# A change to a kernel

A Trainium2 kernel in Tile. Each change is traced through the code before it is run; then its result is given, and at the end why.

## The inputs

From the reference program:

~~~python
D_MODEL = 1024
BATCH = 1
SEQ = 512
DEPTH = 1
D_RNN = D_MODEL
RNN_HEADS = 8
RNN_HEAD_DIM = D_RNN // RNN_HEADS
RNN_CONV_WIDTH = 4
RGLRU_C = 8.0
D_CONV = D_MODEL
CONF_KERNEL = 31
D_FF = ((8 * D_MODEL // 3 + 127) // 128) * 128
N_BRANCH = 2
N_SUBLAYER = 3
FFN_RES_WEIGHT = 0.5
DEEPNORM_ALPHA = (2.0 * DEPTH) ** 0.25
DEEPNORM_BETA = (8.0 * DEPTH) ** -0.25
LN_EPS = 1e-5
IN_SPLITS = (D_RNN, 2 * D_RNN, 2 * D_RNN + 2 * D_CONV, 2 * D_RNN + 2 * D_CONV + D_MODEL)
D_IN = 2 * D_RNN + 2 * D_CONV + N_BRANCH * D_MODEL
kernel_name = "hybrid_rglru_conformer_deepnorm_adaln"
_first_inputs = setup_inputs
_narrow_inputs = setup_inputs
~~~

The reference program's inputs, by name, type and shape:

~~~text
x: float32 [1, 512, 1024]
c: float32 [1, 1024]
ada_w: float32 [1024, 9216]
ada_b: float32 [9216]
ffn1_w_gate: float32 [1024, 2816]
ffn1_w_up: float32 [1024, 2816]
ffn1_w_down: float32 [2816, 1024]
ln1_g: float32 [1024]
ln1_b: float32 [1024]
w_in: float32 [1024, 6144]
rnn_conv_w: float32 [4, 1024]
rnn_conv_b: float32 [1024]
rglru_w_r: float32 [8, 128, 128]
rglru_b_r: float32 [1024]
rglru_w_i: float32 [8, 128, 128]
rglru_b_i: float32 [1024]
rglru_lambda: float32 [1024]
rnn_w_proj: float32 [1024, 1024]
conf_dw_w: float32 [31, 1024]
conf_dw_b: float32 [1024]
conf_ln_g: float32 [1024]
conf_ln_b: float32 [1024]
conf_w_proj: float32 [1024, 1024]
mix_w_out: float32 [1024, 1024]
ln2_g: float32 [1024]
ln2_b: float32 [1024]
ffn2_w_gate: float32 [1024, 2816]
ffn2_w_up: float32 [1024, 2816]
ffn2_w_down: float32 [2816, 1024]
ln3_g: float32 [1024]
ln3_b: float32 [1024]
~~~

## The kernel

This version passes the check below. Parts that the changes do not touch are left out, as marked.

~~~python
from contextlib import ExitStack
import numpy as np
import concourse.bacc as bacc
import concourse.bass as bass
import concourse.tile as tile
from concourse import mybir
from concourse.bass_utils import run_bass_kernel_spmd
F32 = mybir.dt.float32
F32R = mybir.dt.float32r
AF = mybir.ActivationFunctionType
ALU = mybir.AluOpType
P = 128
T = 512
HT = 256
D = 1024
KC = D // P
ALPHA = 2.0 ** 0.25
EPS = 1e-5
NTAP = 31
PARTS = [(0, 8), (8, 6), (14, 8)]
NPAIR = 14
NSPLIT = 6
TAP = 0.66
LC_MEAN, LC_SUMS = 7, 2
HALVES = (slice(0, HT), slice(HT, T))
FULL = slice(0, T)
_VECS = [
    ("ada_b", 9), ("ln1_g", 1), ("ln1_b", 1), ("rnn_conv_w", 4), ("rnn_conv_b", 1),
    ("rglru_b_r", 1), ("rglru_b_i", 1), ("rglru_lambda", 1),
    ("conf_dw_w", NTAP), ("conf_dw_b", 1), ("conf_ln_g", 1), ("conf_ln_b", 1),
    ("ln2_g", 1), ("ln2_b", 1), ("ln3_g", 1), ("ln3_b", 1),
]
_OFF = {}
_n = 0
for _name, _rows in _VECS:
    _OFF[_name] = _n
    _n += _rows * KC
NFIRST = _OFF["ln1_g"]
IDENT0 = _n
NPRM = _n + P
SH1, SC1, G1, SH2, SC2, G2, SH3, SC3, G3 = range(9)
ADA = [(m, k) for m in (G1, SC2, SH2, G2, SC3, SH3, G3) for k in range(KC)]
STRASSEN = (1024, 1024, 1024, 512)
HI_AHEAD, LO_AHEAD = 4, 3
class Body:
    def __init__(self, ctx, tc, d, stream):
        self.tc, self.nc, self.d = tc, tc.nc, d
        nc = self.nc
        pool = lambda name, bufs, **kw: ctx.enter_context(tc.tile_pool(name=name, bufs=bufs, **kw))
        self.const = pool("const", 1)
        self.pairs = pool("pairs", NPAIR)
        self.rawp = pool("raw", 2)
        self.hip = pool("whi", NSPLIT)
        self.lop = pool("wlo", NSPLIT)
        self.tiny = pool("tiny", 2)
        psum = bass.MemoryType.PSUM
        self.mmp = pool("mm", 6, space=psum)
        self.stp = pool("st", 2, space=psum)
        c = lambda name, shape, dt=F32: self.const.tile(shape, dt, name=name)
        self.sc = self.pair("silu_c")
        self.row = self.pair("row")[0:1]
        nc.sync.dma_start(out=self.row, in_=d["c"].rearrange("p (a b) -> p a b", a=2))
        self.prm = c("prm", [P, NPRM])
        self.ident = self.prm[:, IDENT0 : IDENT0 + P]
        self.ones = c("ones", [P, P])
        nc.vector.memset(self.ones, 1.0)
        self.inv_d = c("inv_d", [P, P])
        nc.vector.memset(self.inv_d, 1.0 / D)
        self.inv_2c = c("inv_2c", [P, P], F32R)
# ... lines 70 to 76 left out
        self.U = c("Uh", [P, KC, T], F32R), c("Ul", [P, KC, T], F32R)
        self.H = c("Hh", [P, KC, T], F32R), c("Hl", [P, KC, T], F32R)
        self.slabs = stream
        self.units = [(s, o, n) for s, (_, widths) in enumerate(stream) for o, n in _offsets(widths)]
        self.raws, self.his, self.los = [], [], []
        self.sums = {}
        self.cur = 0
        self.time = 0
        self.due = {}
        self.back = []
        self.budget = 0.0
        self.credit = 0.0
        self.lo_engine = nc.vector
        self.quick = []
        self.waiting, self.active = [], []
        self.active_from, self.last_step, self.steps = {}, {}, 0
        self.done, self.after, self.ending = [], {}, {}
        self.CV = [None] * 4
    def vec(self, name, row=0):
        o = _OFF[name] + row * KC
        return self.prm[:, o : o + KC]
    def col(self, name, k, row=0):
        o = _OFF[name] + row * KC + k
        return self.prm[:, o : o + 1]
    def modv(self, j):
        return self.mod[:, j * KC : (j + 1) * KC]
    def new_drv(self):
        i = self.ndrv
        self.ndrv += 1
        return self.drv[:, i * KC : (i + 1) * KC]
    def pair(self, name):
        return self.pairs.tile([P, 2, T], F32, tag="p", name=name)
    def bank(self, name):
        return self.mmp.tile([P, T], F32, tag="mm", name=name)
    def stat(self, name):
        return self.stp.tile([P, T], F32, tag="st", name=name)
    def hi(self, out, src):
        self.nc.scalar.copy(out=out, in_=src)
    def lo(self, out, src, hi, engine=None):
        (engine or self.nc.vector).tensor_tensor(out=out, in0=src, in1=hi.bitcast(F32), op=ALU.subtract)
    def defer(self, slots, fn):
        self.due.setdefault(self.time + slots, []).append(fn)
    def slot(self):
        self.time += 1
        for fn in self.due.pop(self.time, ()):
            fn()
        self.hi_to(self.cur + HI_AHEAD)
        self.lo_to(self.cur + LO_AHEAD)
        if self.is_strassen(self.cur + HI_AHEAD + 1):
            self.source(self.cur + HI_AHEAD + 1)
        self.checkpoint()
    def checkpoint(self):
        quick, self.quick = self.quick, []
        for n, fn in quick:
            if n:
                self.quick.append((n - 1, fn))
            else:
                fn()
        self.background()
    def later(self, cost, fn):
        self.back.append((cost, fn))
    def until(self, condition):
        self.back.append((None, condition))
    def background(self):
        self.credit = min(self.credit, 0.0) + self.budget / 2
        while self.credit > 0 and self.conv_step():
            pass
        if self.waiting or self.active:
            return
        while self.back and self.credit > 0:
            cost, fn = self.back[0]
            if cost is None and not fn():
                return
            self.back.pop(0)
            if cost is not None:
                self.credit -= cost
                fn()
    def drain(self):
        while self.back or self.due or self.waiting or self.active or self.quick:
            self.budget = 1e9
            self.checkpoint()
            self.time += 1
            for fn in self.due.pop(self.time, ()):
                fn()
        self.budget = 0.0
    def load_to(self, s):
        while len(self.raws) <= min(s, len(self.slabs) - 1):
            j = len(self.raws)
            src, widths = self.slabs[j]
            raw = self.rawp.tile([P, 2048], F32, tag="raw", name=f"raw{j}")
            if widths is STRASSEN:
                self.nc.sync.dma_start(out=raw, in_=src)
                self.sums[j] = [None, None]
            else:
                self.nc.sync.dma_start(out=raw[:, : sum(widths)], in_=src)
            self.raws.append(raw)
    def is_strassen(self, i):
        return i < len(self.units) and self.slabs[self.units[i][0]][1] is STRASSEN
    def sums_to(self, s, half):
        self.load_to(s)
        v = self.nc.vector
        a11, a12, a21, a22 = (self.raws[s][:, q * T : (q + 1) * T] for q in range(4))
        if self.sums[s][half] is not None:
            return
        t = self.sums[s][half] = self.pair(f"sum{s}_{half}")
        if half == 0:
            v.tensor_tensor(out=t[:, 0, :], in0=a21, in1=a22, op=ALU.add)
            v.tensor_tensor(out=t[:, 1, :], in0=t[:, 0, :], in1=a11, op=ALU.subtract)
        else:
            v.tensor_tensor(out=t[:, 0, :], in0=a11, in1=a21, op=ALU.subtract)
            v.tensor_tensor(out=t[:, 1, :], in0=a12, in1=self.sums[s][0][:, 1, :], op=ALU.subtract)
    def source(self, i):
        s, o, n = self.units[i]
        if not self.is_strassen(i):
            return self.raws[s][:, o : o + n]
        if o == 0:
            return self.raws[s][:, :n]
        if o == 3072:
            return self.raws[s][:, 3 * T :]
        self.sums_to(s, o // 1024 - 1)
        return self.sums[s][o // 1024 - 1].rearrange("p a b -> p (a b)")
    def hi_to(self, i):
        while len(self.his) <= min(i, len(self.units) - 1):
            j = len(self.his)
            s, o, n = self.units[j]
            self.load_to(s + 1)
            t = self.hip.tile([P, 1024], F32R, tag="hi", name=f"whi{j}")
            self.hi(t[:, :n], self.source(j))
            self.his.append(t)
    def lo_to(self, i):
        self.hi_to(i)
        while len(self.los) <= min(i, len(self.units) - 1):
            j = len(self.los)
            s, o, n = self.units[j]
            t = self.lop.tile([P, 1024], F32R, tag="lo", name=f"wlo{j}")
            self.lo(t[:, :n], self.source(j), self.his[j][:, :n], self.lo_engine)
            self.los.append(t)
    def unit(self):
        self.slot()
        return self.take()
    def take(self):
        i = self.cur
        self.cur += 1
        self.lo_to(i)
        return self.his[i], self.los[i]
    def mm(self, ps, w, x, first, last, more=False):
        t = self.nc.tensor
        t.matmul(ps, lhsT=w[0], rhs=x[0], start=first, stop=False, skip_group_check=more)
        t.matmul(ps, lhsT=w[0], rhs=x[1], start=False, stop=False, skip_group_check=more)
        t.matmul(ps, lhsT=w[1], rhs=x[0], start=False, stop=last, skip_group_check=more)
    def chunk_mm(self, ps, w, x, k, n, cols=FULL):
        b = slice(k * P, (k + 1) * P)
        self.mm(ps[:, cols], (w[0][:, b], w[1][:, b]), (x[0][:, k, cols], x[1][:, k, cols]), k == 0, k == n - 1)
    def group(self, ps, w, x, n=KC, cols=FULL):
        for k in range(n):
            if k == n // 2 and cols is FULL:
                self.checkpoint()
            self.chunk_mm(ps, w, x, k, n, cols)
    def forms(self, at, gg=None, bb=None):
        v, X = self.nc.vector, self.X
        f, self.T4 = {}, {}
        def quadrant(p, h):
            t = f[p, h] = self.pair(f"q{p}{h}").rearrange("p a (b c) -> p (a b) c", b=2)
            if gg is None:
                hi, lo = (x[:, p::2, HALVES[h]] for x in self.U)
                v.tensor_tensor(out=t, in0=hi.bitcast(F32), in1=lo.bitcast(F32), op=ALU.add)
                return
            for m in range(4):
                k = 2 * m + p
                x, a, b = X[:, k, HALVES[h]], gg[:, k : k + 1], bb[:, k : k + 1]
                if p == h:
                    v.tensor_scalar(out=t[:, m, :], in0=x, scalar1=a, scalar2=b, op0=ALU.mult, op1=ALU.add)
                else:
                    self.nc.scalar.activation(out=t[:, m, :], in_=x, func=AF.Identity, scale=a, bias=b)
        def split(n, src):
            hi, lo = (self.pair(f"T{n}{x}").bitcast(F32R).rearrange("p a (b c) -> p (a b) c", b=2) for x in "hl")
            self.T4[n] = hi, lo
            self.hi(hi, src)
            return lambda: self.lo(lo, src, hi)
        def sub(out, a, b):
            v.tensor_tensor(out=out, in0=a, in1=b, op=ALU.subtract)
        lows = {}
        def one():
            sub(f[0, 0], f[0, 1], f[0, 0])
            quadrant(1, 1)
        def two():
            lows[1] = split(1, f[0, 0])
            quadrant(1, 0)
            sub(f[0, 1], f[1, 1], f[0, 1])
            sub(f[1, 1], f[1, 1], f[0, 0])
        def three():
            lows[2] = split(2, f[1, 1])
            lows[3] = split(3, f[0, 1])
            lows[1]()
            sub(f[1, 0], f[1, 0], f[1, 1])
        def four():
            lows[4] = split(4, f[1, 0])
            lows[2]()
            lows[3]()
        quadrant(0, 1)
        quadrant(0, 0)
        for n, fn in enumerate((one, two, three, four, lambda: lows[4]())):
            self.defer(at + n, fn)
    def tick(self):
        self.time += 1
        for fn in self.due.pop(self.time, ()):
            fn()
    def strassen(self, j, before, lead):
# ... lines 285 to 288 left out
        u, w = self.his[i : i + 4], self.los[i : i + 4]
        b, c, a = (self.bank(n)[:, :HT] for n in ("sb", "sc", "sa"))
        t = self.pair(f"sn{j}")
        p1, d1, p5, d2 = t[:, 0, :HT], t[:, 0, HT:], t[:, 1, :HT], t[:, 1, HT:]
        def quad(p, h):
            return [(self.U[0][:, 2 * k + p, HALVES[h]], self.U[1][:, 2 * k + p, HALVES[h]]) for k in range(4)]
        def form(n):
            return [(self.T4[n][0][:, k, :], self.T4[n][1][:, k, :]) for k in range(4)]
        def product(ps, q, half, x, first=False):
            for k in range(4):
                o = slice(half * T + k * P, half * T + (k + 1) * P)
                self.mm(ps, (u[q][:, o], w[q][:, o]), x[k], first and k == 0, k == 3, not first)
        def ahead(n, lo=False):
            if i + 4 + n < len(self.units):
                (self.lo_to if lo else self.hi_to)(i + 4 + n)
        def sums(half):
            if self.is_strassen(i + 4):
                self.sums_to(self.units[i + 4][0], half)
        before = [lambda: None] * (4 - len(before)) + list(before)
        self.tick()
        product(b, 0, 0, quad(0, 0), first=True)
        lead()
        sums(0)
        ahead(0)
        product(c, 1, 0, form(1), first=True)
        s.copy(out=p1, in_=b)
        before.pop(0)()
        ahead(0, True)
        product(b, 1, 1, form(2))
        s.copy(out=p5, in_=c)
        before.pop(0)()
        sums(1)
        product(a, 0, 1, quad(1, 0), first=True)
        s.copy(out=d1, in_=b)
        ahead(1)
        before.pop(0)()
        self.tick()
        product(b, 2, 0, form(3))
        v.tensor_tensor(out=p1, in0=a, in1=p1, op=ALU.add)
        ahead(1, True)
        product(c, 2, 1, quad(1, 1))
        s.copy(out=d2, in_=b)
        before.pop(0)()
        ahead(2)
        product(b, 3, 0, form(4))
        v.tensor_tensor(out=d2, in0=p5, in1=d2, op=ALU.add)
        v.tensor_tensor(out=d1, in0=c, in1=d1, op=ALU.add)
        ahead(2, True)
        ahead(3)
        ahead(3, True)
        h = t[:, 0, :]
        hi = self.H[0][:, j, :]
        def silu():
            s.activation(out=h, in_=h, func=AF.Silu)
        def mult():
            v.tensor_tensor(out=p1, in0=b, in1=p1, op=ALU.mult)
            v.tensor_tensor(out=d1, in0=d2, in1=d1, op=ALU.mult)
        return silu, mult, lambda: self.hi(hi, h), lambda: self.lo(self.H[1][:, j, :], h, hi)
    def ada_sum(self, raw, j):
        self.nc.vector.scalar_tensor_tensor(out=raw, in0=raw, scalar=1.0, in1=self.sc, op0=ALU.mult, op1=ALU.mult,
                                            accum_out=self.mod[:, j : j + 1])
    def ada_queue(self):
        raws = []
        def load():
            if len(raws) < len(ADA):
                m, k = ADA[len(raws)]
                raws.append(self.pair(f"ada{m}_{k}").rearrange("p a b -> p (a b)"))
                self.nc.sync.dma_start(out=raws[-1], in_=self.d["ada"][m, k])
        def step(i):
            m, k = ADA[i]
            self.ada_sum(raws[i], m * KC + k)
            load()
            if k == 0 and i:
                bias(ADA[i - 1][0])
        def bias(m):
            self.nc.vector.tensor_tensor(out=self.modv(m), in0=self.modv(m), in1=self.vec("ada_b", m), op=ALU.add)
        for _ in range(4):
            load()
        for i in range(len(ADA)):
            self.later(1.14, lambda i=i: step(i))
        self.later(0.0, lambda: bias(ADA[-1][0]))
    def gate_col(self, g, weight):
        v = self.new_drv()
        self.nc.vector.tensor_scalar(out=v, in0=self.modv(g), scalar1=1.0, scalar2=weight, op0=ALU.add, op1=ALU.mult)
        return v
    def affine_cols(self, g, b, sc, sh):
        v = self.nc.vector
        gg, bb, ag, ab = (self.new_drv() for _ in range(4))
        v.scalar_tensor_tensor(out=gg, in0=self.modv(sc), scalar=1.0, in1=self.vec(g), op0=ALU.add, op1=ALU.mult)
        v.scalar_tensor_tensor(out=bb, in0=self.modv(sc), scalar=1.0, in1=self.vec(b), op0=ALU.add, op1=ALU.mult)
        v.tensor_tensor(out=bb, in0=bb, in1=self.modv(sh), op=ALU.add)
        v.tensor_scalar(out=ag, in0=self.vec(g), scalar1=ALPHA, scalar2=None, op0=ALU.mult)
        v.tensor_scalar(out=ab, in0=self.vec(b), scalar1=ALPHA, scalar2=None, op0=ALU.mult)
        return gg, bb, ag, ab
    def scale_residual(self, ag, ab, at=0):
        def one(m):
            x = self.X[:, m, :]
            self.nc.gpsimd.tensor_scalar(out=x, in0=x, scalar1=ag[:, m : m + 1], scalar2=ab[:, m : m + 1],
                                         op0=ALU.mult, op1=ALU.add)
        for m in range(KC):
            self.defer(at + m + 1, lambda m=m: one(m))
    def token_means(self, ps, srcs, n):
        nb = n // P
        for j, src in enumerate(srcs):
            for i in range(nb):
                self.nc.tensor.matmul(ps[:, j * nb + i : j * nb + i + 1], lhsT=src[:, i * P : (i + 1) * P],
                                      rhs=self.inv_d[:, 0:1], start=True, stop=True)
    def deviation(self, nm, sq, mean):
        v = self.nc.vector
        nb = sq.shape[1]
        tl = lambda n: self.tiny.tile([P, nb], F32, tag=n, name=f"{nm}_{n}")
        va, y = tl("va"), tl("y")
        if mean is None:
            v.tensor_scalar(out=va, in0=sq, scalar1=EPS, scalar2=None, op0=ALU.add)
        else:
            w = tl("w")
            v.tensor_copy(out=w, in_=mean)
            v.tensor_tensor(out=w, in0=w, in1=w, op=ALU.mult)
            v.tensor_tensor(out=va, in0=sq, in1=w, op=ALU.subtract)
            v.tensor_scalar(out=va, in0=va, scalar1=0.0, scalar2=EPS, op0=ALU.max, op1=ALU.add)
        self.nc.gpsimd.tensor_tensor(out=y, in0=va, in1=self.half[:, :nb], op=ALU.pow)
        return y
    def diagonals(self, nm, y, scalar=False):
        nb = y.shape[1]
        dg = self.pair(f"{nm}_dg")[:, 0, :].rearrange("p (a b) -> p a b", a=4)[:, :nb, :]
        if scalar:
            for i in range(nb):
                self.nc.scalar.mul(out=dg[:, i, :], in_=self.ident, mul=y[:, i : i + 1])
            return dg
        self.nc.vector.tensor_tensor(out=dg, in0=self.ident.unsqueeze(1).broadcast_to([P, nb, P]),
                        in1=y.unsqueeze(2).broadcast_to([P, nb, P]), op=ALU.mult)
        return dg
    @staticmethod
    def over(row, n):
        return row.unsqueeze(1).broadcast_to([P, n, row.shape[1]])
    def tail(self, name, x, g, cuts):
        nc, X = self.nc, self.X
# ... lines 426 to 431 left out
        class Tail:
            def product(self_, h, i):
                self.group(banks[i], units[i], x, KC, cuts[h])
            def residual(self_, h, i):
                c, m = cuts[h], 4 + i
                v.scalar_tensor_tensor(out=X[:, m, c], in0=banks[i][:, c], scalar=g[:, m : m + 1], in1=X[:, m, c],
                                       op0=ALU.mult, op1=ALU.add)
            def square(self_, h, p):
                sq = st[h][p] = self.pair(f"{name}_sq{h}{p}")[:, :, : size[h]]
                nc.scalar.activation(out=sq, in_=X[:, 2 * p : 2 * p + 2, cuts[h]], func=AF.Square)
            def sums(self_, h, p):
                c = cuts[h]
                v.tensor_tensor(out=s2[:, :, c], in0=s2[:, :, c], in1=X[:, 2 * p : 2 * p + 2, c], op=ALU.add)
                v.tensor_tensor(out=q2[:, :, c], in0=q2[:, :, c], in1=st[h][p], op=ALU.add)
            def combine(self_, h):
                c, n = cuts[h], size[h]
                t = st[h]["t"] = self.pair(f"{name}_sum{h}")
                v.tensor_tensor(out=t[:, 0, :n], in0=s2[:, 0, c], in1=s2[:, 1, c], op=ALU.add)
                v.tensor_tensor(out=t[:, 1, :n], in0=q2[:, 0, c], in1=q2[:, 1, c], op=ALU.add)
            def extend(self_, h, m):
                xs, n, t = X[:, m, cuts[h]], size[h], st[h]["t"]
                sq = self.pair(f"{name}_sq{h}{m}")[:, 0, :n]
                nc.scalar.activation(out=sq, in_=xs, func=AF.Square)
                v.tensor_tensor(out=t[:, 0, :n], in0=t[:, 0, :n], in1=xs, op=ALU.add)
                v.tensor_tensor(out=t[:, 1, :n], in0=t[:, 1, :n], in1=sq, op=ALU.add)
            def stats_before(self_, h):
                n, t, nb = size[h], st[h]["t"], size[h] // P
                st[h]["mu"] = self.stat(f"{name}_mean{h}")[:, :n]
                st[h]["rs"] = self.bank(f"{name}_rs{h}")[:, :n]
                tok = st[h]["tok"] = self.bank(f"{name}_tok{h}")
                self.token_means(tok, [t[:, 0, :], t[:, 1, :]], n)
                nc.tensor.matmul(st[h]["mu"], lhsT=self.inv_d, rhs=t[:, 0, :n], start=True, stop=False)
            def stats_last(self_, h, meanwhile):
                m, n, nb, tok = KC - 1, size[h], size[h] // P, st[h]["tok"]
                xs = X[:, m, cuts[h]]
                sq = self.pair(f"{name}_sq{h}{m}")[:, 0, :n]
                nc.scalar.activation(out=sq, in_=xs, func=AF.Square)
                tl = lambda n: self.tiny.tile([P, nb], F32, tag=n, name=f"{name}_{n}")
                em, eq = tl("em"), tl("eq")
                v.tensor_copy(out=em, in_=tok[:, 0:nb])
                v.tensor_scalar(out=eq, in0=tok[:, nb : 2 * nb], scalar1=EPS, scalar2=None, op0=ALU.add)
                meanwhile()
                w, va, y = tl("w"), tl("va"), tl("y")
# ... lines 475 to 479 left out
                for i in range(nb):
                    c = slice(i, i + 1)
                    v.tensor_scalar(out=va[:, c], in0=tok[:, 3 * nb + i : 3 * nb + i + 1], scalar1=w[:, c],
                                    scalar2=EPS, op0=ALU.add, op1=ALU.max)
                nc.gpsimd.tensor_tensor(out=y, in0=va, in1=self.half[:, :nb], op=ALU.pow)
                st[h]["y"] = y
            def share(self_, h):
                t = st[h]["mus"] = self.pair(f"{name}_mus{h}")[:, 0, : size[h]]
                nc.scalar.copy(out=t, in_=st[h]["mu"])
            def sub_pool(self_, h, p):
                xs = X[:, 2 * p : 2 * p + 2, cuts[h]]
                nc.gpsimd.tensor_tensor(out=xs, in0=xs, in1=self.over(st[h]["mus"], 2), op=ALU.subtract)
            def stats(self_, h):
                n, t = size[h], st[h]["t"]
                st[h]["mu"] = self.stat(f"{name}_mean{h}")[:, :n]
                st[h]["rs"] = self.bank(f"{name}_rs{h}")[:, :n]
                self.token_means(st[h]["rs"], [t[:, 0, :], t[:, 1, :]], n)
                nc.tensor.matmul(st[h]["mu"], lhsT=self.inv_d, rhs=t[:, 0, :n], start=True, stop=True)
            def power(self_, h):
                nb, ps = size[h] // P, st[h]["rs"]
                st[h]["y"] = self.deviation(f"{name}{h}", ps[:, nb : 2 * nb], ps[:, 0:nb])
            def diagonal(self_, h):
                st[h]["dg"] = self.diagonals(f"{name}{h}", st[h]["y"], scalar=True)
            def broadcast(self_, h):
                nc.tensor.matmul(st[h]["rs"], lhsT=self.ones, rhs=st[h]["dg"], start=True, stop=True)
            def sub(self_, h, p):
                xs = X[:, 2 * p : 2 * p + 2, cuts[h]]
                v.tensor_tensor(out=xs, in0=xs, in1=self.over(st[h]["mu"], 2), op=ALU.subtract)
            def mul_pool(self_, h, p):
                r = self.pair(f"{name}_rss{h}")[:, 0, : size[h]]
                v.tensor_copy(out=r, in_=st[h]["rs"])
                xs = X[:, 2 * p : 2 * p + 2, cuts[h]]
                nc.gpsimd.tensor_tensor(out=xs, in0=xs, in1=self.over(r, 2), op=ALU.mult)
            def mul(self_, h, p):
                xs = X[:, 2 * p : 2 * p + 2, cuts[h]]
                v.tensor_tensor(out=xs, in0=xs, in1=self.over(st[h]["rs"], 2), op=ALU.mult)
        return Tail()
    def boundary(self, name, x, g, cc):
        nc, X, U = self.nc, self.X, self.U
        gg, bb = cc[:2]
        t = self.tail(name, x, g, HALVES)
        fs = {}
        def scaled(out, h, m):
            k = slice(m, m + 1)
            nc.scalar.activation(out=out, in_=X[:, m, HALVES[h]], func=AF.Identity, scale=gg[:, k], bias=bb[:, k])
        def hi(h, p):
            for m in (2 * p, 2 * p + 1):
                scaled(U[0][:, m, HALVES[h]], h, m)
        def full(h, p, fast=False):
            f = fs[h, p] = self.pair(f"{name}_uf{h}{p}")[:, :, :HT]
            for j in range(2):
                m = 2 * p + j
                if fast:
                    k = slice(m, m + 1)
                    nc.vector.tensor_scalar(out=f[:, j, :], in0=X[:, m, HALVES[h]], scalar1=gg[:, k], scalar2=bb[:, k],
                                            op0=ALU.mult, op1=ALU.add)
                else:
                    scaled(f[:, j, :], h, m)
        def lo(h, p):
            pr = slice(2 * p, 2 * p + 2)
            self.lo(U[1][:, pr, HALVES[h]], fs[h, p], U[0][:, pr, HALVES[h]])
        def head(h, *ks):
            for k in ks:
                for b, w in zip(hb, units):
                    self.chunk_mm(b, w, U, k, KC, HALVES[h])
# ... lines 545 to 631 left out
    def finish(self, name, x, g):
        nc, X = self.nc, self.X
        v = nc.vector
        t = self.tail(name, x, g, HALVES)
        def out(h, p, engines):
            for m, e in zip((2 * p, 2 * p + 1), engines):
                xs, a, b = X[:, m, HALVES[h]], self.col("ln3_g", m), self.col("ln3_b", m)
                if e is nc.scalar:
                    e.activation(out=xs, in_=xs, func=AF.Identity, scale=a, bias=b)
                else:
                    e.tensor_scalar(out=xs, in0=xs, scalar1=a, scalar2=b, op0=ALU.mult, op1=ALU.add)
            ms = slice(2 * p, 2 * p + 2)
            nc.sync.dma_start(out=self.d["out"][:, ms, HALVES[h]], in_=X[:, ms, HALVES[h]])
        act, pool = nc.scalar, nc.gpsimd
        for i in range(4):
            t.product(0, i)
# ... lines 648 to 696 left out
    def ln_front(self, name, x, g):
# ... lines 698 to 718 left out
        q1 = self.pair(name + "_q1")
        nc.scalar.activation(out=q, in_=X[:, 0:2, :], func=AF.Square)
        nc.scalar.activation(out=q1, in_=X[:, 2:4, :], func=AF.Square)
        v.tensor_tensor(out=s, in0=X[:, 0:2, :], in1=X[:, 2:4, :], op=ALU.add)
        v.tensor_tensor(out=q, in0=q, in1=q1, op=ALU.add)
    def swiglu(self, pg, pu, j):
        h = self.swiglu_begin(pg, j)
        return lambda: self.swiglu_end(h, pu, j)
    def swiglu_begin(self, pg, j):
        h = self.pair(f"h{j}")[:, 0, :]
        self.nc.scalar.activation(out=h, in_=pg, func=AF.Silu)
        return h
    def swiglu_steps(self, h, pu, j):
        hi = self.H[0][:, j, :]
        return (lambda: self.nc.vector.tensor_tensor(out=h, in0=pu, in1=h, op=ALU.mult), lambda: self.hi(hi, h),
                lambda: self.lo(self.H[1][:, j, :], h, hi))
    def swiglu_end(self, h, pu, j):
        mult, hi, lo = self.swiglu_steps(h, pu, j)
        mult()
        hi()
        self.defer(1, lo)
    def ffn(self, name, first, gcol, forms=None):
        nc, X = self.nc, self.X
        for p, (f0, nf) in enumerate(PARTS):
            left, lead = (), lambda: None
            for f in range(f0, f0 + nf):
                if f < first:
                    continue
                if self.is_strassen(self.cur):
                    left, lead = self.strassen(f - f0, left, lead), lambda: None
                    continue
                pg, pu = self.bank("g"), self.bank("u")
                self.group(pg, self.unit(), self.U)
                h = self.swiglu_begin(pg, f - f0)
                self.group(pu, self.unit(), self.U)
                if self.is_strassen(self.cur):
                    lead, *left = self.swiglu_steps(h, pu, f - f0)
                else:
                    self.swiglu_end(h, pu, f - f0)
            for fn in left:
                fn()
            if p + 1 == forms:
                self.forms(1)
            if p == 0:
                g = gcol()
            if p == len(PARTS) - 1:
                self.ln_front(name, self.H, g)
                return g
            for m in range(KC):
                ps = self.bank("y")
                self.group(ps, self.unit(), self.H, nf)
                nc.vector.scalar_tensor_tensor(out=X[:, m, :], in0=ps, scalar=g[:, m : m + 1], in1=X[:, m, :],
                                               op0=ALU.mult, op1=ALU.add)
    def startup(self):
        nc, X = self.nc, self.X
        v = nc.vector
        ps = [self.bank(f"st{i}") for i in range(6)] + [self.stat(f"st{i}") for i in range(2)]
        ada, raws, w, uf = {}, {}, {}, {}
        def load_ada(k, m):
            r = ada[k, m] = self.pair(f"ada{m}_{k}").rearrange("p a b -> p (a b)")
            nc.sync.dma_start(out=r, in_=self.d["ada"][m, k])
        def load_x(k):
            nc.sync.dma_start(out=X[:, k, :], in_=self.d["xT"][k])
        def load_w(k, c0=0, c1=2 * T):
            if k % 2 == 0 and c0 == 0:
                raws[k // 2] = self.rawp.tile([P, 2048], F32, tag="raw", name=f"straw{k}")
            r = raws[k // 2][:, k % 2 * 1024 : (k % 2 + 1) * 1024]
            nc.sync.dma_start(out=r[:, c0:c1], in_=self.d["start"][k, :, c0:c1])
            if c1 < 2 * T:
                return
            w[k] = (self.hip.tile([P, 1024], F32R, tag="hi", name=f"sthi{k}"),
                    self.lop.tile([P, 1024], F32R, tag="lo", name=f"stlo{k}"), r)
        def total(k, m):
            j = m * KC + k
            self.ada_sum(ada.pop((k, m)), j)
            c, b = self.mod[:, j : j + 1], self.col("ada_b", k, m)
            if m == SC1:
                v.scalar_tensor_tensor(out=c, in0=c, scalar=1.0, in1=b, op0=ALU.add, op1=ALU.add)
            else:
                v.tensor_tensor(out=c, in0=c, in1=b, op=ALU.add)
        def scaled(k):
            s, h = (self.mod[:, m * KC + k : m * KC + k + 1] for m in (SC1, SH1))
            uf[k] = self.pair(f"uf{k}")[:, 0, :]
            for o in (self.U[0][:, k, :], uf[k]):
                nc.scalar.activation(out=o, in_=X[:, k, :], func=AF.Identity, scale=s, bias=h)
        def low(k):
            self.lo(self.U[1][:, k, :], uf.pop(k), self.U[0][:, k, :])
        def mm(k, a, b, banks=range(8)):
            for i in banks:
                nc.tensor.matmul(ps[i], lhsT=w[k][a][:, i * P : (i + 1) * P], rhs=self.U[b][:, k, :],
                                 start=k == 0 and (a, b) == (0, 0), stop=k == KC - 1 and (a, b) == (1, 0))
        def load(k):
            load_ada(k, SC1)
            load_ada(k, SH1)
            load_x(k)
            load_w(k)
        load_ada(0, SC1)
        load_ada(0, SH1)
        nc.sync.dma_start(out=self.prm[:, :NFIRST], in_=self.d["prm"][:, :NFIRST])
        load_x(0)
        load_w(0, 0, T)
# ... lines 820 to 824 left out
        for i in range(2):
            nc.tensor.matmul(ps[i], lhsT=self.ones[0:1, :], rhs=self.row[:, i, :], start=True, stop=True)
            nc.scalar.activation(out=self.sc[:, i, :], in_=ps[i], func=AF.Silu)
        self.sc = self.sc.rearrange("p a b -> p (a b)")
        for _ in range(5):
            nc.tensor.matmul(ps[7], lhsT=self.ones, rhs=warm, start=True, stop=True)
        total(0, SC1)
        total(0, SH1)
        hi, lo, raw = w[0]
# ... lines 834 to 837 left out
        for k in range(KC):
            n = k + 1
            if k + 2 < KC:
                load(k + 2)
            if k and n < KC:
                total(n, SC1)
            low(k)
# ... lines 845 to 852 left out
            if n < KC:
                mm(k, 0, 1)
                mm(k, 1, 0)
            else:
                self.lo_to(1)
                for i in range(4):
                    mm(k, 0, 1, (i, 4 + i))
                    mm(k, 1, 0, (i, 4 + i))
        nc.sync.dma_start(out=self.prm[:, NFIRST:], in_=self.d["prm"][:, NFIRST:])
        ends = [self.swiglu(ps[i], ps[4 + i], i) for i in range(4)]
        for e in ends:
            e()
        for m in range(KC):
            self.defer(m + 1, lambda m=m: nc.gpsimd.tensor_scalar(
                out=X[:, m, :], in0=X[:, m, :], scalar1=ALPHA, scalar2=None, op0=ALU.mult))
    def conv(self, c, glu):
        self.waiting.append((c, glu))
    def conv_begin(self):
        c, glu = self.waiting.pop(0)
        acc = self.stat(f"cv{c}")
        self.nc.scalar.activation(out=acc, in_=glu, func=AF.Identity, scale=self.col("conf_dw_w", c, NTAP - 1),
                                  bias=self.col("conf_dw_b", c))
        self.active.append([c, glu, acc, 0])
        self.active_from[c] = self.steps + 4
    def conv_step(self):
        while self.waiting and len(self.active) < 2:
            self.conv_begin()
        if not self.active:
            return False
        self.steps += 1
        if self.steps in self.after:
            self.after.pop(self.steps)()
        a = self.ending.pop(self.steps, None)
        if a in self.active:
            self.conv_end(a)
            while self.waiting and len(self.active) < 2:
                self.conv_begin()
        live = [a for a in self.active if a[3] < NTAP - 1]
# ... lines 891 to 905 left out
    def conv_end(self, a):
        c, _, acc, _ = a
        self.nc.scalar.copy(out=self.conv_out(c), in_=acc)
        self.active.remove(a)
        self.done.append(c)
        p = c // 2
        if {2 * p, 2 * p + 1} <= set(self.done) and p < 3:
            self.after[self.steps + 3] = lambda: self.conv_sum(p)
    def conv_out(self, c):
        p = c // 2
        if self.CV[p] is None:
            self.CV[p] = self.pair(f"CV{p}")
        return self.CV[p][:, c % 2, :]
    def conv_sum(self, p):
        v, CV = self.nc.vector, self.CV
        if p == 1:
            self.lc_sum = self.pair("lc_sum")
        if p:
            v.tensor_tensor(out=self.lc_sum, in0=CV[0] if p == 1 else self.lc_sum, in1=CV[p], op=ALU.add)
            self.credit -= 1.14
# ... lines 926 to 929 left out
        def fold(t):
            v.tensor_tensor(out=t[:, 0, :], in0=t[:, 0, :], in1=t[:, 1, :], op=ALU.add)
        def mean():
            st["mu"] = self.stat("lc_mu")
            nc.tensor.matmul(st["mu"], lhsT=self.inv_d, rhs=self.lc_sum[:, 0, :], start=True, stop=True)
# ... lines 935 to 938 left out
        def centre(p):
            self.lo_engine = v
            v.tensor_tensor(out=CV[p], in0=CV[p], in1=self.over(st["mu"], 2), op=ALU.subtract)
        def square(p):
            st[f"q{p}"] = self.pair(f"lc_q{p}")
            nc.scalar.activation(out=st[f"q{p}"], in_=CV[p], func=AF.Square)
        def gather(p):
            v.tensor_tensor(out=st["q0"], in0=st["q0"], in1=st[f"q{p}"], op=ALU.add)
# ... lines 947 to 955 left out
        def sums():
            st["tok"] = self.stat("lc_tok")
            self.token_means(st["tok"], [st["q0"][:, 0, :]], T)
        self.later(0.0, lambda: self.quick.append((LC_SUMS, sums)))
        self.until(lambda: "tok" in st)
        def dev():
            st["dg"] = self.diagonals("lc", self.deviation("lc", st["tok"][:, 0:4], None))
            def bc():
                st["rs"] = self.stat("lc_rs")
                nc.tensor.matmul(st["rs"], lhsT=self.ones, rhs=st["dg"], start=True, stop=True)
            self.quick.append((1, bc))
        self.later(1.6, dev)
        self.until(lambda: "rs" in st)
        def scale(p):
            v.tensor_tensor(out=CV[p], in0=CV[p], in1=self.over(st["rs"], 2), op=ALU.mult)
        def silu(p):
            for j in range(2):
                m = 2 * p + j
                x = CV[p][:, j, :]
                nc.scalar.activation(out=x, in_=x, func=AF.Silu, scale=self.col("conf_ln_g", m), bias=self.col("conf_ln_b", m))
        def split(p):
            hi = self.U[0][:, 2 * p : 2 * p + 2, :]
            self.hi(hi, CV[p])
            return lambda: self.lo(self.U[1][:, 2 * p : 2 * p + 2, :], CV[p], hi)
# ... lines 980 to 990 left out
    def softplus_cols(self):
        v, s = self.nc.vector, self.nc.scalar
        lam = self.vec("rglru_lambda")
        sp, nsp, e, z, z2, q = (self.new_drv() for _ in range(6))
        def begin():
            s.activation(out=e, in_=lam, func=AF.Abs)
            s.activation(out=e, in_=e, func=AF.Exp, scale=-1.0)
            v.memset(q, 1.0 / 17)
        def ratio():
            v.tensor_scalar(out=z2, in0=e, scalar1=2.0, scalar2=None, op0=ALU.add)
            v.reciprocal(out=z2, in_=z2)
            v.tensor_tensor(out=z, in0=e, in1=z2, op=ALU.mult)
            v.tensor_tensor(out=z2, in0=z, in1=z, op=ALU.mult)
        def term(n):
            v.tensor_tensor(out=q, in0=q, in1=z2, op=ALU.mult)
            v.tensor_scalar(out=q, in0=q, scalar1=1.0 / n, scalar2=None, op0=ALU.add)
        def end():
            v.scalar_tensor_tensor(out=q, in0=q, scalar=2.0, in1=z, op0=ALU.mult, op1=ALU.mult)
            v.tensor_scalar(out=z, in0=lam, scalar1=-1.0, scalar2=0.0, op0=ALU.mult, op1=ALU.max)
            v.tensor_tensor(out=q, in0=q, in1=z, op=ALU.add)
            v.tensor_scalar(out=sp, in0=q, scalar1=8.0, scalar2=None, op0=ALU.mult)
            v.tensor_scalar(out=nsp, in0=q, scalar1=-8.0, scalar2=None, op0=ALU.mult)
        self.later(1.0, begin)
        self.later(1.0, ratio)
        for n in range(15, 0, -2):
            self.later(0.5, lambda n=n: term(n))
        self.later(1.0, end)
        return sp, nsp
    def rglru(self, mp, xc, gg, rg, sp, nsp):
        nc = self.nc
        v, s = nc.vector, nc.scalar
        pr = slice(2 * mp, 2 * mp + 2)
        hi, lo = self.H[0][:, pr, :], self.H[1][:, pr, :]
        r, i_, th = self.pair(f"r{mp}"), self.pair(f"i{mp}"), self.pair(f"th{mp}")
        for j in range(2):
            m = 2 * mp + j
            for i, (b, t) in enumerate((("rglru_b_r", r), ("rglru_b_i", i_))):
                ps = self.bank("ri")
                w = slice((2 * i + j) * P, (2 * i + j + 1) * P)
                self.mm(ps, (rg[0][:, w], rg[1][:, w]), (hi[:, j, :], lo[:, j, :]), True, True)
                s.activation(out=t[:, j, :], in_=ps, func=AF.Sigmoid, bias=self.col(b, m))
        for j in range(2):
            m = 2 * mp + j
            s.activation(out=th[:, j, :], in_=r[:, j, :], func=AF.Tanh, scale=sp[:, m : m + 1])
        def gated():
            v.tensor_tensor(out=xc, in0=xc, in1=i_, op=ALU.mult)
        def decay():
            for j in range(2):
                m = 2 * mp + j
                s.activation(out=r[:, j, :], in_=r[:, j, :], func=AF.Exp, scale=nsp[:, m : m + 1])
            s.activation(out=i_, in_=r, func=AF.Square)
        def power():
            v.scalar_tensor_tensor(out=th, in0=i_, scalar=1.0, in1=th, op0=ALU.add, op1=ALU.mult)
        def root():
            s.activation(out=th, in_=th, func=AF.Sqrt)
            self.quick.append((1, scan))
        def scan():
            v.tensor_tensor(out=xc, in0=xc, in1=th, op=ALU.mult)
            for j in range(2):
                v.tensor_tensor_scan(out=i_[:, j, :], data0=r[:, j, :], data1=xc[:, j, :], initial=0.0,
                                     op0=ALU.mult, op1=ALU.add)
        def out():
            v.tensor_tensor(out=i_, in0=i_, in1=gg, op=ALU.mult)
        for n, fn in enumerate((gated, decay, power, root, out, lambda: self.hi(hi, i_), lambda: self.lo(lo, i_, hi))):
            self.defer(n + 1, fn)
    def mixer(self, hb, g, cols):
        nc = self.nc
        v, s = nc.vector, nc.scalar
        self.lo_engine = nc.gpsimd
        gl = {}
        def glu(c, pb=None, pa=None):
            if c % 2 == 0:
                gl[0] = self.pair(f"glu{c}")
            x = gl[0][:, c % 2, :]
            if pb is None:
                pb, pa = self.bank("cb"), self.bank("ca")
                self.group(pb, self.unit(), self.U)
            s.activation(out=x, in_=pb, func=AF.Sigmoid)
            if c > 1:
                self.group(pa, self.unit(), self.U)
            v.tensor_tensor(out=x, in0=pa, in1=x, op=ALU.mult)
            self.conv(c, x)
        self.budget = 4.4
        glu(0, hb[0], hb[1])
        glu(1, hb[2], hb[3])
# ... lines 1076 to 1078 left out
        glu(3)
        self.budget = 3.2
        for mp in range(4):
            xc, gg = self.pair(f"xc{mp}"), self.pair(f"gg{mp}")
            for j in range(2):
                m = 2 * mp + j
                ps = self.bank("xr")
                self.group(ps, self.unit(), self.U)
                x = xc[:, j, :]
                s.activation(out=x, in_=ps, func=AF.Identity, scale=self.col("rnn_conv_w", m, 3),
                             bias=self.col("rnn_conv_b", m))
                for tap in (2, 1, 0):
                    n = 3 - tap
# ... lines 1092 to 1098 left out
            glu(4 + mp)
            pg = [self.bank("gr") for _ in range(2)]
            for j in range(2):
                self.group(pg[j], self.unit(), self.U)
            for j in range(2):
                s.activation(out=gg[:, j, :], in_=pg[j], func=AF.Gelu_apprx_tanh)
            self.defer(2, lambda mp=mp, xc=xc, gg=gg, w=self.take(): self.rglru(mp, xc, gg, w, sp, nsp))
        gates_done = [False]
        self.conv_norm(lambda: gates_done[0])
        self.budget = 4.8
        both = []
        for name in ("ma", "sb"):
            gates = [self.pair(f"{name}{p}") for p in range(4)]
            both.append(gates)
            for m in range(KC):
                ps = self.bank("gate")
                self.group(ps, self.unit(), self.U)
                s.activation(out=gates[m // 2][:, m % 2, :], in_=ps, func=AF.Sigmoid)
        ma, sb = both
        gates_done[0] = True
        for m in range(KC):
            ps = self.bank("ya")
            self.group(ps, self.unit(), self.H)
            t = ma[m // 2][:, m % 2, :]
            v.tensor_tensor(out=t, in0=ps, in1=t, op=ALU.mult)
        self.drain()
        self.lo_engine = nc.vector
        for m in range(KC):
            ps = self.bank("yb")
            self.group(ps, self.unit(), self.U)
            t = sb[m // 2][:, m % 2, :]
            v.tensor_tensor(out=t, in0=ps, in1=t, op=ALU.mult)
            v.tensor_tensor(out=t, in0=t, in1=ma[m // 2][:, m % 2, :], op=ALU.add)
            hi = self.H[0][:, m, :]
            self.hi(hi, t)
            self.defer(1, lambda m=m, t=t, hi=hi: self.lo(self.H[1][:, m, :], t, hi))
        self.ln_front("l2", self.H, g)
    def run(self):
        nc, d, X = self.nc, self.d, self.X
        self.startup()
        self.ada_queue()
        self.softplus = self.softplus_cols()
        self.budget = 2.5
        g1 = self.ffn("l1", 4, lambda: self.gate_col(G1, 0.5), 2)
        self.drain()
        c2 = self.affine_cols("ln1_g", "ln1_b", SC2, SH2)
        hb = self.boundary("l1", self.H, g1, c2)
        g2 = self.gate_col(G2, 1.0)
        self.mixer(hb, g2, c2)
        c3 = self.affine_cols("ln2_g", "ln2_b", SC3, SH3)
        self.budget = 0.0
        hb = self.boundary("l2", self.H, g2, c3)
        self.forms(1, *c3[:2])
        ends = [self.swiglu(hb[2 * i], hb[2 * i + 1], i) for i in range(2)]
        for e in ends:
            e()
        self.scale_residual(*c3[2:], 4)
        g3 = self.ffn("l3", 2, lambda: self.gate_col(G3, 0.5))
        self.finish("l3", self.H, g3)
def _offsets(widths):
    return [(sum(widths[:i]), n) for i, n in enumerate(widths)]
def _unit(w, j, k0=0, kn=KC):
    a = w.reshape(-1, P, w.shape[1])[k0 : k0 + kn, :, j * P : (j + 1) * P]
    return a.transpose(1, 0, 2).reshape(P, -1)
def _layout(i):
    out = {}
    cols = [np.asarray(i[n], np.float32).reshape(-1, P).T for n, _ in _VECS]
    out["prm"] = np.concatenate(cols + [np.eye(P, dtype=np.float32)], axis=1)
    out["xT"] = i["x"][0].T.reshape(KC, P, T)
    out["c"] = i["c"].reshape(1, D)
    out["ada"] = i["ada_w"].T.reshape(9, KC, P, D)
    wide, six, rg, order = [], [], [], []
    def slab(*units):
        a = np.concatenate(units, axis=1)
        n = units[0].shape[1]
        to = six if n == 6 * P else wide
        order.append(("six" if n == 6 * P else "wide", len(to), [n] * len(units)))
        to.append(a)
    def both(w, k0=0, kn=KC, blocks=range(KC)):
        b = list(blocks)
        for j in range(0, len(b), 2):
            slab(_unit(w, b[j], k0, kn), _unit(w, b[j + 1], k0, kn))
    def ffn(n, first, seven=D):
        wg, wu, wd = (i[f"ffn{n}_w_{s}"] for s in ("gate", "up", "down"))
        for f0, nf in PARTS:
            for f in range(max(f0, first), f0 + nf):
                if f < seven:
                    slab(_unit(wg, f), _unit(wu, f))
                    continue
                a = [_unit(w, f).reshape(P, 4, 2, P) for w in (wg, wu)]
                order.append(("wide", len(wide), STRASSEN))
                wide.append(np.concatenate([x[:, :, q].reshape(P, T) for x in a for q in range(2)], axis=1))
            both(wd, f0, nf)
    wg, wu = i["ffn1_w_gate"], i["ffn1_w_up"]
    out["start"] = np.concatenate([wg[:, : 4 * P], wu[:, : 4 * P]], axis=1).reshape(KC, P, 8 * P)
    ffn(1, 4, PARTS[2][0])
    xr, gr, ca, cb, ga, gb = (i["w_in"][:, n * D : (n + 1) * D] for n in range(6))
    for c in range(4):
        slab(_unit(cb, c), _unit(ca, c))
    wr, wi = i["rglru_w_r"], i["rglru_w_i"]
    for mp in range(4):
        both(xr, blocks=(2 * mp, 2 * mp + 1))
        slab(_unit(cb, 4 + mp), _unit(ca, 4 + mp))
        both(gr, blocks=(2 * mp, 2 * mp + 1))
        order.append(("rg", mp, [4 * P]))
        rg.append(np.concatenate([w[2 * mp + j] for w in (wr, wi) for j in range(2)], axis=1))
    both(ga)
    both(gb)
    both(i["rnn_w_proj"])
    both(i["conf_w_proj"])
    both(i["mix_w_out"])
    ffn(2, 0, 4)
    out["wide"], out["six"], out["rg"] = np.stack(wide), np.stack(six), np.stack(rg)
    return {n: np.ascontiguousarray(a) for n, a in out.items()}, order
def kernel(**inputs):
    arrays, order = _layout({n: np.asarray(a) for n, a in inputs.items()})
    nc = bacc.Bacc("TRN2", target_bir_lowering=False, num_devices=1)
    d = {n: nc.dram_tensor(f"in_{n}", a.shape, mybir.dt.from_np(a.dtype), kind="ExternalInput").ap()
         for n, a in arrays.items()}
    d["out"] = nc.dram_tensor("out_y", (P, KC, T), F32, kind="ExternalOutput").ap()
    stream = [(d[n][j], widths) for n, j, widths in order]
    with tile.TileContext(nc) as tc, ExitStack() as ctx:
        with tc.manual_schedule():
            Body(ctx, tc, d, stream).run()
    r = run_bass_kernel_spmd(nc, [{f"in_{n}": a for n, a in arrays.items()}], core_ids=[0])
    return np.ascontiguousarray(r.results[0]["out_y"].transpose(2, 1, 0).reshape(1, T, D))
~~~

## The check

Each version is built for the chip and then run in the instruction-level simulator with its race detector on. The run must end, and the outputs must be finite and agree with the reference within bounds. A version can fail by a data race, a semaphore race, a deadlock, NaN or inf, wrong values, a read of memory that it has not written, or a refusal by the build. The simulator fills memory that was never written with NaN and refuses most reads of bytes that still belong to an earlier tile. Tile gives a tile its slot at its first write; tiles of one tag take their slots in the order in which the code first writes them, while other ready work may be reordered; a deadlock over slots is found when the kernel is built.

## Change 1, to the kernel above

~~~diff
--- before.py
+++ after.py
@@ -22,6 +22,7 @@
 NSPLIT = 6
 TAP = 0.66
 LC_MEAN, LC_SUMS = 7, 2
+SEVEN, SUMS = 0.6, (1.4, 2.2, 2.5)
 HALVES = (slice(0, HT), slice(HT, T))
 FULL = slice(0, T)
 _VECS = [
@@ -39,7 +40,7 @@
 IDENT0 = _n
 NPRM = _n + P
 SH1, SC1, G1, SH2, SC2, G2, SH3, SC3, G3 = range(9)
-ADA = [(m, k) for m in (G1, SC2, SH2, G2, SC3, SH3, G3) for k in range(KC)]
+ADA = [[(m, k) for m in ms for k in range(KC)] for ms in ((G1, SC2, SH2, G2), (SC3, SH3, G3))]
 STRASSEN = (1024, 1024, 1024, 512)
 HI_AHEAD, LO_AHEAD = 4, 3
 class Body:
@@ -249,7 +250,10 @@
                 else:
                     self.nc.scalar.activation(out=t[:, m, :], in_=x, func=AF.Identity, scale=a, bias=b)
         def split(n, src):
-            hi, lo = (self.pair(f"T{n}{x}").bitcast(F32R).rearrange("p a (b c) -> p (a b) c", b=2) for x in "hl")
+            if n == 1 and gg is None:
+                hi, lo = (x[:, 0::2, HALVES[1]] for x in self.U)
+            else:
+                hi, lo = (self.pair(f"T{n}{x}").bitcast(F32R).rearrange("p a (b c) -> p (a b) c", b=2) for x in "hl")
             self.T4[n] = hi, lo
             self.hi(hi, src)
             return lambda: self.lo(lo, src, hi)
@@ -318,6 +322,7 @@
         s.copy(out=p5, in_=c)
         before.pop(0)()
         sums(1)
+        self.background()
         product(a, 0, 1, quad(1, 0), first=True)
         s.copy(out=d1, in_=b)
         ahead(1)
@@ -336,6 +341,7 @@
         ahead(2, True)
         ahead(3)
         ahead(3, True)
+        self.background()
         h = t[:, 0, :]
         hi = self.H[0][:, j, :]
         def silu():
@@ -347,26 +353,25 @@
     def ada_sum(self, raw, j):
         self.nc.vector.scalar_tensor_tensor(out=raw, in0=raw, scalar=1.0, in1=self.sc, op0=ALU.mult, op1=ALU.mult,
                                             accum_out=self.mod[:, j : j + 1])
-    def ada_queue(self):
+    def ada_queue(self, blocks):
         raws = []
         def load():
-            if len(raws) < len(ADA):
-                m, k = ADA[len(raws)]
+            if len(raws) < len(blocks):
+                m, k = blocks[len(raws)]
                 raws.append(self.pair(f"ada{m}_{k}").rearrange("p a b -> p (a b)"))
-                self.nc.sync.dma_start(out=raws[-1], in_=self.d["ada"][m, k])
+                self.nc.gpsimd.dma_start(out=raws[-1], in_=self.d["ada"][m, k])
         def step(i):
-            m, k = ADA[i]
+            m, k = blocks[i]
             self.ada_sum(raws[i], m * KC + k)
             load()
-            if k == 0 and i:
-                bias(ADA[i - 1][0])
+            if k == KC - 1:
+                bias(m)
         def bias(m):
             self.nc.vector.tensor_tensor(out=self.modv(m), in0=self.modv(m), in1=self.vec("ada_b", m), op=ALU.add)
-        for _ in range(4):
+        for _ in range(3):
             load()
-        for i in range(len(ADA)):
+        for i in range(len(blocks)):
             self.later(1.14, lambda i=i: step(i))
-        self.later(0.0, lambda: bias(ADA[-1][0]))
     def gate_col(self, g, weight):
         v = self.new_drv()
         self.nc.vector.tensor_scalar(out=v, in0=self.modv(g), scalar1=1.0, scalar2=weight, op0=ALU.add, op1=ALU.mult)
@@ -745,6 +750,7 @@
                 if f < first:
                     continue
                 if self.is_strassen(self.cur):
+                    self.budget = SEVEN * bool(self.budget)
                     left, lead = self.strassen(f - f0, left, lead), lambda: None
                     continue
                 pg, pu = self.bank("g"), self.bank("u")
@@ -759,6 +765,8 @@
                 fn()
             if p + 1 == forms:
                 self.forms(1)
+            if self.budget:
+                self.budget = SUMS[p]
             if p == 0:
                 g = gcol()
             if p == len(PARTS) - 1:
@@ -1123,6 +1131,11 @@
             v.tensor_tensor(out=t, in0=ps, in1=t, op=ALU.mult)
         self.drain()
         self.lo_engine = nc.vector
+        self.sc = self.pair("silu_c2").rearrange("p a b -> p (a b)")
+        nc.gpsimd.dma_start(out=self.sc, in_=self.d["c"].broadcast_to([P, D]))
+        s.activation(out=self.sc, in_=self.sc, func=AF.Silu)
+        self.ada_queue(ADA[1])
+        self.budget = 2.4
         for m in range(KC):
             ps = self.bank("yb")
             self.group(ps, self.unit(), self.U)
@@ -1136,15 +1149,16 @@
     def run(self):
         nc, d, X = self.nc, self.d, self.X
         self.startup()
-        self.ada_queue()
+        self.ada_queue(ADA[0])
         self.softplus = self.softplus_cols()
         self.budget = 2.5
-        g1 = self.ffn("l1", 4, lambda: self.gate_col(G1, 0.5), 2)
+        g1 = self.ffn("l1", 4, lambda: self.gate_col(G1, 0.5), 1)
         self.drain()
         c2 = self.affine_cols("ln1_g", "ln1_b", SC2, SH2)
         hb = self.boundary("l1", self.H, g1, c2)
         g2 = self.gate_col(G2, 1.0)
         self.mixer(hb, g2, c2)
+        self.drain()
         c3 = self.affine_cols("ln2_g", "ln2_b", SC3, SH3)
         self.budget = 0.0
         hb = self.boundary("l2", self.H, g2, c3)
@@ -1191,7 +1205,7 @@
             both(wd, f0, nf)
     wg, wu = i["ffn1_w_gate"], i["ffn1_w_up"]
     out["start"] = np.concatenate([wg[:, : 4 * P], wu[:, : 4 * P]], axis=1).reshape(KC, P, 8 * P)
-    ffn(1, 4, PARTS[2][0])
+    ffn(1, 4, PARTS[1][0])
     xr, gr, ca, cb, ga, gb = (i["w_in"][:, n * D : (n + 1) * D] for n in range(6))
     for c in range(4):
         slab(_unit(cb, c), _unit(ca, c))
~~~

### Trace

**Step 1: the diff, in order.**
- New constants `SEVEN` and `SUMS` set budgets.
- `ADA` becomes two lists: 32 blocks (G1, SC2, SH2, G2) and 24 blocks (SC3, SH3, G3).
- `forms.split(1)` without `gg` writes `U[:, 0::2, 256:512]` instead of two pairs (tag `p`, 14 slots).
- `strassen` gains two `background()` calls.
- `ada_queue(blocks)` loads by `gpsimd` DMA, keeps three blocks ahead, and adds the bias at `k == KC - 1`.
- `ffn` sets budgets. Late in the mixer, `silu_c2` is rebuilt from `d["c"]` and the second queue starts.
- `run` calls `ffn(..., 1)` and adds a drain. `_layout` makes f >= 8 of FFN 1 Strassen.

**Step 2: do layout and consumer agree?** `ffn(1, 4, PARTS[1][0])` gives `seven = 8`. Blocks f = 4..7 are plain gate/up slabs. Parts 1 and 2 (f = 8..21) are four-unit `STRASSEN` slabs, with down slabs of width 768 after part 1. The consumer branches on `is_strassen(self.cur)`, which reads the same order list. `forms(1)` runs at `p + 1 == 1`, ahead of the first Strassen slab. Its work is deferred over slots 1..5, and the eight `y` units supply eight slots, so `T4` is complete in time.

**Step 3: is the U quadrant free?** T1 overwrites even chunks, columns 256:512, which is quadrant (0,1). `product` reads `quad(0,0)`, `quad(1,0)` and `quad(1,1)`, never (0,1). `quadrant(0, 1)` reads the old values when `forms` is called; the split comes in `two`, two slots later. Plain groups on U belong to part 0 and are already emitted. The `y` groups read H. With both later parts Strassen, no full-U read occurs until `boundary` rewrites U through `hi` and `lo`. The view is [P,4,256], like `f[0,0]`; its dtype is F32R, and `form(1)` slices it as it does the others. The hi/lo pair is written by `self.hi` and `lows[1]()` before use, so this closes.

**Step 4: is G1 complete at `gcol()`?** Four plain f values give 4 × 4 = 16 background calls (slot and mid-group), each adding 1.25. The first call runs two steps (1.25, 0.11, -1.03), and later calls run about one each. Some 17 steps are emitted, against the eight that G1 needs. `bias(m)` fires in the eighth, over all eight columns. The other three vectors are finished by `self.drain()` before `affine_cols` and `gate_col(G2)`.

**Step 5: when does the first queue end?** The blocks cost 32 × 1.14 = 36.5 and softplus 7. Part 0 gives 20, its `y` loop 16 × 0.7 = 11.2, and part 1 gives 6 × 2 × 0.3 = 3.6, in total 34.8. The queue is therefore still alive through the Strassen run of part 1. Its pairs must be counted there.

**Step 6: pairs while forming.** Persistent ones are `silu_c` and three raws, 4 in all. At the call, the last `h` plus q01 and q00 make 7. In the slot of `one` the deferred low part frees `h`, and `one` adds q11: 7. `two` adds q10: 8. `three` adds the hi parts of T2 and T3: 10; `lows[1]` then frees q00: 9. `four` adds T4's hi part: 10, and then `lows[2]` and `lows[3]` add two lo parts as q11 and q01 go: 10. `lows[4]` leaves 10. The first slab's sums, from `source(cur+5)` at the fifth and sixth `y` units, bring 12. At the seventh and eighth units, `lo_to(cur+3)` covers u1 and u2 and ends them: 10.

**Step 7: pairs in Strassen.** For j = 0: `sums(0)` 11, `sn0` 12, `sums(1)` 13. For a middle j the previous `sn` lives until the fourth `before.pop`: 10 + 1 = 11, then `sums(0)` 12, the new `sn` at its first write 13 and `sums(1)` 14. The new `background()` follows right there. Does a step need a fifteenth? `step` emits `ada_sum(raws[i])` first, the last use of that raw, and then `load()`, so the count stays at 14. `ahead(1, True)` and `ahead(2, True)` end the two sums before the next slab's are made. For the last f the next units are plain, so no sums are added. The peak is exactly `NPAIR`, with every release earlier in program order; no slot cycle results. Keeping T1 in pairs would have exceeded it.

**Step 8: a blocked load on GpSimd.** A DMA waiting for a slot holds later GpSimd work. The release it needs is an earlier Vector access, and that access depends only on earlier instructions. No circular wait follows. The load is a plain F32 copy, which the Trainium skill's DMA page allows from GpSimd. Tile supplies the completion waits for `ada_sum`.

**Step 9: raw and split slots.** With six-wide units after part 1, `ahead(1, True)` precedes `ahead(2)`, so the first down slab is consumed before the third load needs its buffer. For `hi`, four current plus two ahead makes six; the seventh needs the slot of u1 or u0, whose last readers `product(b, 1, 1, ...)` and `product(a, 0, 1, ...)` are already emitted. The entry lines of `strassen` are left out, so how u3's low part is requested there is not visible.

**Step 10: the second queue.** After `drain()` the mixer holds `ma` and `sb`, 8 pairs; adding `silu_c2` and three raws gives 12. The DMA writes all of [P,1024] from the (1, D) source broadcast over partitions; a repeated source is allowed by the skill's DMA page. SiLU runs in place after it. `self.sc` is rebound before `ada_queue(ADA[1])` and keeps the [P,1024] shape that `ada_sum` expects. The old queue's steps were drained, so none picks up the new name early. `ln_front` is partly left out, so its peak cannot be totalled; `ma` and `sb` are dying by then.

**Step 11: the new drain and budgets.** `self.drain()` after the mixer finishes SC3, SH3 and G3 before `affine_cols`, and sets the budget to 0. In FFN 2, `SEVEN * bool(0.0)` is 0 and `if self.budget` skips, so the extra background calls find an empty list. `conv_step` returns False with nothing waiting or active. The same drain already stands between `ln_front` and `boundary` for l1.

**Step 12: weighing.** No printed line yields a fault. The riskiest new access is T1 inside U, closed by `product` never taking `quad(0, 1)` and by `forms` reading that quadrant before `two`. Next is the pair count of 14 of 14, closed by `ada_sum` preceding `load()`. The remaining doubt lies in the omitted parts of `ln_front` and `strassen`. The forecast is that the version passes.

Verdict before the run: it passes the check (chance of passing: 86 in 100).

### Result

The version passed the check. It also gave the right result on a Trainium2 chip.

## Why change 1 passed

A near version deadlocked:

~~~text
DeadlockException: Deadlock detected!
Tile raw63_5834 (needed by I-5835, InstDMACopy from kernel.py::172) is waiting for a slot of tag 'raw' of pool 'raw' (bufs=2); all of that tag's slots are held by raw61_5692, raw62_5754.
Tile lc_q1_5779 (needed by I-5780, InstActivation from kernel.py::952) is waiting for a slot of tag 'p' of pool 'pairs' (bufs=14); all of that tag's slots are held by CV0_4244, CV1_4803, CV2_5273, CV3_5611, lc_q0_5764, ma0_5032, ma1_5033, ma2_5034, ma3_5035, sb0_5391, sb1_5392, sb2_5393, sb3_5394, silu_c_81.
If the tiles on a line above must be live at the same time, raise bufs= for their tag or give some of them another tag.
[cut]
~~~

From that version to this one:

~~~diff
--- before.py
+++ after.py
@@ -1132,4 +1132,7 @@
         self.drain()
         self.lo_engine = nc.vector
+        self.sc = self.pair("silu_c2").rearrange("p a b -> p (a b)")
+        nc.gpsimd.dma_start(out=self.sc, in_=self.d["c"].broadcast_to([P, D]))
+        s.activation(out=self.sc, in_=self.sc, func=AF.Silu)
         self.ada_queue(ADA[1])
         self.budget = 2.4
~~~

The riskiest place is the pair pool inside the mixer. Splitting `ADA` moves 24 `ada_sum` steps behind the mixer's `self.drain()`, and each reads `self.sc`. The near version kept the old tile for them. Its message lists 14 holders of tag 'p': CV0 to CV3, lc_q0, ma0 to ma3, sb0 to sb3 and silu_c_81, while lc_q1 waits.

None can leave first. `gather` needs lc_q1 before lc_q0 can go, the CV pairs are still to be scaled, and `ma` and `sb` are read in the later "yb" loop. silu_c is read only by steps queued after that drain.

The passing version rebinds `self.sc = self.pair("silu_c2")...` after the drain, reloads `c` and applies SiLU. The old tile's last reader is then in `self.ada_queue(ADA[0])`, emptied by the drain before `boundary`. That leaves 13 holders, and lc_q1 takes the fourteenth slot. silu_c2 comes when the CV and lc pairs are finished: with `ma`, `sb` and three raws it makes 12.

The original kernel was protected because its single queue ended before the mixer. The raw63 wait is likely a consequence. The deciding rule, slots held until the last access, comes from the code and the message.

The trace in hindsight. The real risk was only partly reached. Step 10 counts 12 pairs after the drain and checks that the name is rebound, but never counts the pairs inside `conv_norm` or says that silu_c must die before the mixer. Steps 3, 6 and 7 do close the other change to the pool, T1 in U and a peak of 14.

Step 4 is false in "Some 17 steps are emitted": sixteen calls of 1.25 give 20, and steps of 1.14 run while credit is positive, so 18 run. G1 still has its eight.

Steps 9, 10 and 12 left doubts on omitted lines of `strassen` and `ln_front`; the pass settles those for this version, and the chip run gave the right result.

To carry over. When part of a background queue is moved past a phase that fills a tile pool, check which older tiles its steps still read, and count them at that phase's peak as well as where the queue restarts.
